# A change to a kernel

A Trainium2 kernel in Tile. Each change is traced through the code before it is run; then its result is given, and at the end why.

## The inputs

From the reference program:

~~~python
D_MODEL = 1024
BATCH = 1
SEQ = 512
DEPTH = 2
DEC_BATCH = 1
DEC_SEQ = 256
PAST_LEN = 128
GRID_W = 64
D_FF = 2816
N_MOD = 9
LRU_W = 384
LRU_BLOCKS = 6
LRU_BS = LRU_W // LRU_BLOCKS
LRU_C = 8.0
CONV_W = 4
RWKV_HEADS = 4
RWKV_HD = 64
RWKV_W = RWKV_HEADS * RWKV_HD
W_LORA = 64
A_LORA = 64
G_LORA = 128
RWKV_IN = 3 * RWKV_W + W_LORA + A_LORA + G_LORA
ATT_HEADS = 6
ATT_KV = 2
ATT_G = ATT_HEADS // ATT_KV
ATT_HD = 64
ATT_Q = ATT_HEADS * ATT_HD
ATT_KVW = ATT_KV * ATT_HD
Q_BLOCK = 128
ROPE_THETA = 10000.0
ROPE_PAIRS = ATT_HD // 4
D_MIX = LRU_W + RWKV_W + ATT_Q
D_IN = 2 * LRU_W + RWKV_IN + ATT_Q + 2 * ATT_KVW
NORM_EPS = 1e-6
GN_EPS = 64e-5
kernel_name = "hybrid_bidir_hymba_encoder"
~~~

The reference program's inputs, by name, type and shape:

~~~text
x_prompt: float32 [1, 512, 1024]
x_sample: float32 [1, 256, 1024]
c_prompt: float32 [1, 1024]
c_sample: float32 [1, 1024]
w_ada: float32 [2, 1024, 9216]
b_ada: float32 [2, 9216]
norm_g: float32 [2, 3, 1024]
ffn_w_in: float32 [2, 2, 1024, 5632]
ffn_w_out: float32 [2, 2, 2816, 1024]
w_mix_in: float32 [2, 1024, 2432]
w_mix_out: float32 [2, 1024, 1024]
lru_conv_w: float32 [2, 4, 384]
lru_conv_b: float32 [2, 384]
lru_w_gate_a: float32 [2, 2, 6, 64, 64]
lru_b_gate_a: float32 [2, 2, 384]
lru_w_gate_x: float32 [2, 2, 6, 64, 64]
lru_b_gate_x: float32 [2, 2, 384]
lru_lambda: float32 [2, 2, 384]
rwkv_mu: float32 [2, 1024]
rwkv_w_up: float32 [2, 2, 64, 256]
rwkv_w0: float32 [2, 2, 256]
rwkv_a_up: float32 [2, 64, 256]
rwkv_a0: float32 [2, 2, 256]
rwkv_g_up: float32 [2, 128, 256]
rwkv_k_k: float32 [2, 256]
rwkv_k_a: float32 [2, 256]
rwkv_r_k: float32 [2, 4, 64]
rwkv_ln_g: float32 [2, 256]
rwkv_ln_b: float32 [2, 256]
attn_q_norm: float32 [2, 64]
attn_k_norm: float32 [2, 64]
~~~

## The kernel

This version passes the check below. Parts that the changes do not touch are left out, as marked.

~~~python
from contextlib import ExitStack
import concourse.bass as bass
import concourse.tile as tile
from concourse import mybir
from concourse._compat import with_exitstack
F32 = mybir.dt.float32
F32R = mybir.dt.float32r
I32 = mybir.dt.int32
AF = mybir.ActivationFunctionType
ALU = mybir.AluOpType
AX = mybir.AxisListType
DM = 1024
KD = 8
SP, SS = 512, 256
T = SP + SS
SEQS = ((0, SP), (SP, SS))
DEPTH = 2
NF = 22
GROUPS = ((0, 6), (6, 6), (12, 5), (17, 5))
NORM_EPS = 1e-6
GN_EPS = 64e-5
EV = (1, 2)
DEC = 0.6065306597126334
SHUF = [i ^ 16 for i in range(32)]
P_BADA, P_NG, P_CW, P_CB, P_BA, P_BX, P_LAM = 0, 72, 96, 108, 111, 117, 123
P_MU, P_W0, P_A0, P_KK, P_KA, P_RK, P_LG, P_LB, P_QN, P_KN = 129, 137, 141, 145, 147, 149, 151, 153, 155, 156
NPRM = 157
C_ID, C_BLK, C_ONE, C_SMF, C_SMB, C_M1F, C_M1B, C_LVF, C_LVB, C_B2 = 0, 128, 256, 384, 512, 640, 672, 704, 832, 960
NCST = 962
NSLOT = (19, 19)
MAGIC = float(0x5F3759DF)
SLACK = 0.6
LOOK = 1
NW = (4, 2)
class Thread:
    def __init__(self, gen, dense, prio):
        self.gen, self.dense, self.prio = gen, dense, prio
        self.ready, self.cond, self.done = 0.0, None, False
class Sched:
    def __init__(self, ratio):
        self.t, self.threads, self.ratio, self.debt = 0.0, [], ratio, 0.0
    def spawn(self, gen, dense=False, prio=0):
        th = Thread(gen, dense, prio)
        th.ready = self.t
        self.threads.append(th)
        return th
    def step(self, th):
        try:
            r = next(th.gen)
        except StopIteration:
            th.done = True
            self.threads.remove(th)
            return
        th.cond = None
        if callable(r):
            th.cond = r
        else:
            th.ready = self.t + r
    def run(self):
        while self.threads:
            act = [th for th in self.threads if th.cond is None or th.cond()]
            assert act, "stuck"
            now = [th for th in act if th.ready <= self.t + 1e-9]
            if not now:
                self.t = min(th.ready for th in act)
                continue
            dn = sorted((th for th in now if th.dense), key=lambda h: (h.prio() if callable(h.prio) else h.prio, h.ready))
            sn = sorted((th for th in now if not th.dense), key=lambda h: (h.prio() if callable(h.prio) else h.prio, h.ready))
            t0 = self.t
            if sn and (self.debt <= SLACK or not dn):
                self.step(sn[0])
                self.debt += (self.t - t0) * self.ratio
            else:
                self.step(dn[0])
                self.debt = max(0.0, self.debt - (self.t - t0))
class Seq:
    def __init__(self, i):
        self.i = i
        self.o, self.n = SEQS[i]
        self.nch = self.n // 64
        self.nt = self.n // 128
@with_exitstack
def trunk_kernel(ctx, tc, xT, cT, wada, wfi, wfo, wmi, wmo, prm, gatew, loraw, cst, rope, scanm, outT, dbg=None):
    nc = tc.nc
    V, A, G, PE = nc.vector, nc.scalar, nc.gpsimd, nc.tensor
    sch = Sched(1.0)
    const = ctx.enter_context(tc.tile_pool(name="const", bufs=1))
    wsp = ctx.enter_context(tc.tile_pool(name="wsp", bufs=NW[0]))
    wraw = ctx.enter_context(tc.tile_pool(name="wraw", bufs=NW[1]))
    adap = ctx.enter_context(tc.tile_pool(name="ada", bufs=2))
    sl = [ctx.enter_context(tc.tile_pool(name=f"slots{i}", bufs=NSLOT[i])) for i in range(2)]
    sm = ctx.enter_context(tc.tile_pool(name="small", bufs=5))
    tiny = ctx.enter_context(tc.tile_pool(name="tiny", bufs=8))
    psd = ctx.enter_context(tc.tile_pool(name="psd", bufs=4, space=bass.MemoryType.PSUM))
    pss = ctx.enter_context(tc.tile_pool(name="pss", bufs=4, space=bass.MemoryType.PSUM))
    dram = ctx.enter_context(tc.tile_pool(name="dram", bufs=1, space=bass.MemoryType.DRAM))
    def slot(q, name, w=None, dt=F32):
        return sl[q.i].tile([128, 2, w or q.n], dt, name=name, tag="s")
    def dbank(n=512, name="db"):
        return psd.tile([128, n], F32, name=name, tag="d")
    def sbank(n=512, name="sb"):
        return pss.tile([128, n], F32, name=name, tag="m")
    def small(w, name="m"):
        t = sm.tile([128, SP + 4], F32, name=name, tag="m")
        return t[:, 0:w]
    def tn(w, name="t"):
        return tiny.tile([128, w], F32, name=name, tag="t")
    def dump(name, q, ap):
        if dbg is not None and name in dbg:
            nc.sync.dma_start(out=dbg[name][:, q.o:q.o + q.n], in_=ap)
    def mm(out, lhsT, rhs, start=True, stop=True):
        PE.matmul(out, lhsT, rhs, start=start, stop=stop, skip_group_check=True)
        k, m, n = lhsT.shape[0], lhsT.shape[-1], rhs.shape[-1]
        if rhs.dtype == F32R:
            sch.t += (n / 2.4 if n >= 256 else 213) * 1e-3
        else:
            conc = 1.0
            if m <= 32:
                conc = 4.0
            elif m <= 64:
                conc = 2.0
            sch.t += max(4 * max(n, m) / 2.4 / conc, 33.0) * 1e-3
    def trp(out, src, idn):
        PE.transpose(out, src, idn)
        sch.t += 0.11
    cs = const.tile([128, NCST], F32, name="cs")
# ... lines 127 to 134 left out
    eye32 = const.tile([128, 32], F32, name="eye32")
    for q in range(4):
        G.tensor_copy(eye32[32 * q:32 * q + 32, :], ident[32 * q:32 * q + 32, 32 * q:32 * q + 32])
    cc = const.tile([128, KD, 2], F32, name="cc")
    nc.sync.dma_start(out=cc, in_=cT)
    sc = const.tile([128, KD, 32], F32, name="sc")
    G.memset(sc, 0.0)
    th_c = const.tile([128, KD, 2], F32, name="th_c")
    A.activation(out=th_c, in_=cc, func=AF.Tanh, scale=0.5)
    V.scalar_tensor_tensor(out=th_c, in0=th_c, scalar=1.0, in1=cc, op0=ALU.add, op1=ALU.mult)
    V.tensor_scalar(sc[:, :, 0:2], th_c, 0.5, None, ALU.mult)
    pr = [const.tile([128, NPRM], F32, name=f"pr{l}") for l in range(DEPTH)]
    nc.sync.dma_start(out=pr[0], in_=prm[0])
    def new_x(q):
        q.xd = [slot(q, f"x{k}") for k in range(4)]
        q.x = [q.xd[k // 2][:, k % 2, :] for k in range(KD)]
    PS, SS_ = Seq(0), Seq(1)
    for q in (PS, SS_):
        new_x(q)
        q.osp = [dram.tile([3, 128, 2, q.n], F32, name=f"osp{q.i}{l}") for l in range(DEPTH)]
        q.xsp = [dram.tile([4, 128, 2, q.n], F32, name=f"xsp{q.i}{l}") for l in range(DEPTH)]
# ... lines 156 to 158 left out
    rp = const.tile([128, 2, SP], F32, name="rp")
    smk = const.tile([128, SP], F32, name="smk")
    gw = const.tile([128, 12, 64], F32, name="gw")
    lw = const.tile([128, 768], F32, name="lw")
    modT = [const.tile([128, 9, KD, 2], F32, name=f"mod{l}") for l in range(DEPTH)]
    scl = [const.tile([128, 3, KD, 2], F32, name=f"scl{l}") for l in range(DEPTH)]
    gat = [const.tile([128, 3, KD, 2], F32, name=f"gat{l}") for l in range(DEPTH)]
    mods_done = set()
    def ada(l, m, lat):
        ps = sbank(256, name="adaps")
        for k in range(KD):
            for jj in range(2):
                u = adap.tile([128, 512], F32, name="adaw", tag="adaw")
                nc.sync.dma_start(out=u, in_=wada[l * 9 + m, k][:, jj * 512:jj * 512 + 512])
                for j in range(2):
                    r = 64 * jj + 32 * j
                    mm(ps[r:r + 32, :], sc[:, k, :], u[:, j * 256:j * 256 + 256], start=(k == 0), stop=(k == KD - 1))
                yield lat
        t = small(256, name="adat")
        V.transpose(out=t, in_=ps)
        V.tensor_tensor(out=modT[l][:, m], in0=t.rearrange("p (a s) -> p a s", s=32)[:, :, 0:2],
                        in1=pr[l][:, P_BADA + m * 8:P_BADA + m * 8 + 8].unsqueeze(2).to_broadcast([128, KD, 2]), op=ALU.add)
        i, w = divmod(m, 3)
        if w == 1:
            V.scalar_tensor_tensor(out=scl[l][:, i], in0=modT[l][:, m], scalar=1.0,
                                   in1=pr[l][:, P_NG + i * 8:P_NG + i * 8 + 8].unsqueeze(2).to_broadcast([128, KD, 2]),
                                   op0=ALU.add, op1=ALU.mult)
        if w == 2:
            V.tensor_scalar(gat[l][:, i], modT[l][:, m], 1.0 if i == 1 else 0.25, None, ALU.mult)
        mods_done.add((l, m))
    def ada_rest():
        for l in range(DEPTH):
            for m in (1, 0, 2, 4, 3, 5, 7, 6, 8):
                if (l, m) not in mods_done:
                    yield from ada(l, m, 2.0)
    def wload(src, n):
        raw = wraw.tile([128, 1024], F32, name="wr", tag="wr")[:, :n]
        nc.sync.dma_start(out=raw, in_=src)
        hi = wsp.tile([128, 1024], F32R, name="wh", tag="wh")
        lo = wsp.tile([128, 1024], F32R, name="wl", tag="wl")
        A.activation(out=hi[:, :n], in_=raw, func=AF.Copy)
        V.tensor_tensor(out=lo[:, :n], in0=raw, in1=hi[:, :n].bitcast(F32), op=ALU.subtract)
        return hi, lo
    def weight_list():
        for l in range(DEPTH):
            for fi in range(2):
                if fi == 1:
                    for mt in range(19):
                        yield wmi[l, mt], 1024
                    for m in range(8):
                        yield wmo[l, m], 1024
                prev = None
                for f0, nf in GROUPS:
                    for p in range(f0, f0 + nf):
                        yield wfi[l, fi, 2 * p], 1024
                        yield wfi[l, fi, 2 * p + 1], 1024
                        if prev is not None:
                            for m in range(8):
                                yield wfo[l, fi, m, :, prev[0] * 128:(prev[0] + prev[1]) * 128], prev[1] * 128
                            prev = None
                    prev = (f0, nf)
                for m in range(8):
                    yield wfo[l, fi, m, :, prev[0] * 128:(prev[0] + prev[1]) * 128], prev[1] * 128
    def wget(q):
        while len(q.wq) < LOOK + 1:
            nx = next(q.wl, None)
            if nx is None:
                break
            q.wq.append(wload(*nx))
        return q.wq.pop(0)
    def mm3(out, w, xs, every):
        wh, wl = w
        nk = len(xs)
        for q, (xh, xl) in enumerate(xs):
            for i, (a, b) in enumerate(((wh, xh), (wh, xl), (wl, xh))):
                mm(out, a[:, q * 128:q * 128 + 128], b, start=(q == 0 and i == 0), stop=(q == nk - 1 and i == 2))
            if q % every == every - 1:
                yield 0.0
    def split(hi, lo, src):
        A.activation(out=hi, in_=src, func=AF.Copy)
        V.tensor_tensor(out=lo, in0=src, in1=hi.bitcast(F32), op=ALU.subtract)
    def rsqrt(out, v, n):
        sh = tiny.tile([128, n], I32, name="sh", tag="t")
        V.tensor_scalar(sh, v.bitcast(I32), 1, None, ALU.logical_shift_right)
        y = tn(n, name="y0")
        V.tensor_scalar(y.bitcast(I32), sh, -1.0, MAGIC, ALU.mult, ALU.add)
        t = tn(n, name="nt")
        for k in range(3):
            V.tensor_tensor(out=t, in0=y, in1=y, op=ALU.mult)
            V.scalar_tensor_tensor(out=t, in0=t, scalar=-0.5, in1=v, op0=ALU.mult, op1=ALU.mult)
            V.scalar_tensor_tensor(out=out if k == 2 else y, in0=t, scalar=1.5, in1=y, op0=ALU.add, op1=ALU.mult)
    def bc_rsqrt(ps, n, mul, add, clamp=None):
        nb = n // 32
        tT = small(n, name="tT")
        V.transpose(out=tT, in_=ps)
# ... lines 254 to 262 left out
        V.transpose(out=rB.rearrange("p (b i) -> p b i", i=32), in_=y.unsqueeze(2).to_broadcast([128, nb, 32]))
        return rB
    def pair(q, name):
        t = slot(q, name, dt=F32R)
        return t[:, 0, :], t[:, 1, :]
    class Norm:
        def __init__(self, q, l, i):
            self.q, self.l, self.i = q, l, i
            self.acc = None
        def add(self, m):
            q = self.q
            if m == 0:
                self.acc = slot(q, "acc")[:, 0, :]
                A.activation(out=self.acc, in_=q.x[0], func=AF.Square)
                return
            s = small(q.n, name="sq")
            A.activation(out=s, in_=q.x[m], func=AF.Square)
            (V if m == 7 else G).tensor_tensor(out=self.acc, in0=self.acc, in1=s, op=ALU.add)
        def finish(self):
            q, l, i = self.q, self.l, self.i
            ps = sbank(q.n, name="ssp")
            mm(ps, ones, self.acc)
            rB = bc_rsqrt(ps, q.n, 1.0 / DM, NORM_EPS)
            self.x = []
            for k in range(KD):
                xh, xl = pair(q, "xn")
                t = small(q.n, name="nx")
                V.tensor_tensor(out=t, in0=q.x[k], in1=rB, op=ALU.mult)
                V.tensor_scalar(t, t, scl[l][:, i, k, q.i:q.i + 1], modT[l][:, 3 * i, k, q.i:q.i + 1], ALU.mult, ALU.add)
                split(xh, xl, t)
                self.x.append((xh, xl))
            return self.x
    def out_proj(q, l, i, xs, nrm, every):
        for m in range(8):
            w = wget(q)
            ps = dbank(q.n, name="ops")
            yield from mm3(ps, w, xs, every)
            V.scalar_tensor_tensor(out=q.x[m], in0=ps, scalar=gat[l][:, i, m, q.i:q.i + 1], in1=q.x[m], op0=ALU.mult, op1=ALU.add)
            if nrm is not None:
                nrm.add(m)
    def ffn(q, l, i, xs, nrm):
        ev = EV[q.i]
        pend = None
        for gi, (f0, nf) in enumerate(GROUPS):
            at = []
            for p in range(f0, f0 + nf):
                wg = wget(q)
                if q.i == 0:
                    pg, pu = dbank(name="pg"), dbank(name="pu")
                else:
                    pb = dbank(name="pb")
                    pg, pu = pb[:, 0:SS], pb[:, SS:2 * SS]
                yield from mm3(pg, wg, xs, ev)
                wu = wget(q)
                yield from mm3(pu, wu, xs, ev)
                s0 = small(q.n, name="sg")
                A.activation(out=s0, in_=pg, func=AF.Tanh, scale=0.5)
                V.scalar_tensor_tensor(out=s0, in0=s0, scalar=1.0, in1=pg, op0=ALU.add, op1=ALU.mult)
                V.tensor_tensor(out=s0, in0=s0, in1=pu, op=ALU.mult)
                ah, al = pair(q, "an")
                split(ah, al, s0)
                at.append((ah, al))
                if pend is not None:
                    yield from pend
                    pend = None
            last = gi == len(GROUPS) - 1
            pend = out_proj(q, l, i, at, nrm if last else None, ev)
        yield from pend
    prm_d = {}
    def prep_params(l):
        p = pr[l]
        d = {}
        d["mu1"] = const.tile([128, 8], F32, name=f"mu1_{l}")
        G.tensor_scalar(d["mu1"], p[:, P_MU:P_MU + 8], -1.0, 1.0, ALU.mult, ALU.add)
        d["muh"] = const.tile([128, 8], F32, name=f"muh_{l}")
        G.tensor_scalar(d["muh"], p[:, P_MU:P_MU + 8], 0.5, None, ALU.mult)
        d["ka1"] = const.tile([128, 2], F32, name=f"ka1_{l}")
        G.tensor_scalar(d["ka1"], p[:, P_KA:P_KA + 2], -0.5, 1.0, ALU.mult, ALU.add)
        d["kah"] = const.tile([128, 2], F32, name=f"kah_{l}")
        G.tensor_scalar(d["kah"], p[:, P_KA:P_KA + 2], 0.5, None, ALU.mult)
        d["bh"] = const.tile([128, 12], F32, name=f"bh_{l}")
        G.tensor_scalar(d["bh"], p[:, P_BA:P_BA + 12], 0.5, None, ALU.mult)
        d["wah"] = const.tile([128, 8], F32, name=f"wah_{l}")
# ... lines 346 to 348 left out
        A.activation(out=ab, in_=lam, func=AF.Abs)
        e = tn(6, name="e")
        A.activation(out=e, in_=ab, func=AF.Exp, scale=-1.0)
        e2 = tn(6, name="e2")
        V.tensor_scalar(e2, e, 2.0, None, ALU.add)
        V.reciprocal(out=e2, in_=e2)
        s = tn(6, name="s_")
        V.tensor_tensor(out=s, in0=e, in1=e2, op=ALU.mult)
        s2 = tn(6, name="s2")
        V.tensor_tensor(out=s2, in0=s, in1=s, op=ALU.mult)
# ... lines 359 to 362 left out
        V.scalar_tensor_tensor(out=u, in0=u, scalar=1.0, in1=s, op0=ALU.add, op1=ALU.mult)
        r = tn(6, name="r_")
        V.tensor_scalar(r, lam, -1.0, 0.0, ALU.mult, ALU.max)
        d["sp8"] = const.tile([128, 6], F32, name=f"sp8_{l}")
        V.scalar_tensor_tensor(out=d["sp8"], in0=u, scalar=2.0, in1=r, op0=ALU.mult, op1=ALU.add)
        V.tensor_scalar(d["sp8"], d["sp8"], 4.0, None, ALU.mult)
        d["sn8"] = const.tile([128, 6], F32, name=f"sn8_{l}")
        V.tensor_scalar(d["sn8"], d["sp8"], -1.0, None, ALU.mult)
        prm_d[l] = d
    def rope_apply(q, src, name):
        n = q.n
        rot = slot(q, "rot")
        V.stream_shuffle(out=rot.rearrange("p a n -> p (a n)"), in_=src.rearrange("p a n -> p (a n)"), mask=SHUF)
        dst = slot(q, name)
        G.tensor_tensor(out=dst, in0=src, in1=rp[:, 0, 0:n].unsqueeze(1).to_broadcast([128, 2, n]), op=ALU.mult)
        V.tensor_tensor(out=rot, in0=rot, in1=rp[:, 1, 0:n].unsqueeze(1).to_broadcast([128, 2, n]), op=ALU.mult)
        V.tensor_tensor(out=dst, in0=dst, in1=rot, op=ALU.add)
        return dst
    def mix_in(q, l, xs, M):
        p, d_, n = pr[l], prm_d[l], q.n
        M.sq, M.qs, M.xc, M.gy, M.f = [], [], [], [], []
        for mt in range(19):
            w = wget(q)
            ps = dbank(n, name="mip")
            yield from mm3(ps, w, xs, EV[q.i])
            if mt < 4:
                if mt % 2 == 0:
                    s, g = slot(q, "sqz"), slot(q, "qg")
                e = mt % 2
                A.activation(out=s[:, e, :], in_=ps, func=AF.Square)
                c = P_QN if mt < 3 else P_KN
                V.tensor_scalar(g[:, e, :], ps, p[:, c:c + 1], None, ALU.mult)
                M.sq.append(s[:, e, :])
                if e == 1:
                    r = rope_apply(q, g, "qr")
                    M.qs += [r[:, 0, :], r[:, 1, :]]
            elif mt == 4:
                M.vf = small(n, name="vf")
                A.activation(out=M.vf, in_=ps, func=AF.Copy)
                M.stage = 1
            elif mt < 8:
                c = mt - 5
                zp = small(n + 3, name="zp")
                G.memset(zp[:, 0:2], 0.0)
                G.memset(zp[:, n + 2:n + 3], 0.0)
                A.activation(out=zp[:, 2:2 + n], in_=ps, func=AF.Copy)
                if c % 2 == 0:
                    xd = slot(q, "xc")
                xc = xd[:, c % 2, :]
                cw = P_CW + c * 4
                V.tensor_scalar(xc, zp[:, 0:n], p[:, cw:cw + 1], p[:, P_CB + c:P_CB + c + 1], ALU.mult, ALU.add)
                for j in range(1, 4):
                    V.scalar_tensor_tensor(out=xc, in0=zp[:, j:j + n], scalar=p[:, cw + j:cw + j + 1], in1=xc,
                                           op0=ALU.mult, op1=ALU.add)
                M.xc.append(xc)
            elif mt < 11:
                c = mt - 8
                if c == 0:
                    gd = [xd, slot(q, "gy")]
                gy = gd[0][:, 1, :] if c == 0 else gd[1][:, c - 1, :]
                yv, y2 = small(n, name="yv"), small(n, name="y2")
                A.activation(out=yv, in_=ps, func=AF.Copy)
                A.activation(out=y2, in_=ps, func=AF.Square)
                V.scalar_tensor_tensor(out=y2, in0=y2, scalar=1.0 / 0.044715, in1=yv, op0=ALU.add, op1=ALU.mult)
                A.activation(out=y2, in_=y2, func=AF.Tanh, scale=0.7978845608028654 * 0.044715)
                V.scalar_tensor_tensor(out=gy, in0=y2, scalar=1.0, in1=yv, op0=ALU.add, op1=ALU.mult)
                M.gy.append(gy)
                M.stage = 2 if mt == 10 else 1
            else:
                i = mt - 11
                zp = small(n + 2, name="zr")
                G.memset(zp[:, 0:1], 0.0)
                G.memset(zp[:, n + 1:n + 2], 0.0)
                if i % 2 == 0:
                    fd = slot(q, "f")
                ft = fd[:, i % 2, :]
                A.activation(out=zp[:, 1:1 + n], in_=ps, func=AF.Copy)
# ... lines 440 to 445 left out
                if i == 7:
                    A.activation(out=ft, in_=ft, func=AF.Tanh, scale=0.5)
                    V.tensor_scalar(ft, ft, 0.5, 0.5, ALU.mult, ALU.add)
                M.f.append(ft)
        M.stage = 3
    def attention(q, l, M):
        n, nt = q.n, q.nt
        yield lambda: M.stage >= 1
        yield 4.0
        rps = sbank(3 * nt * 2, name="rqps")
        for j in range(3):
            for t in range(nt):
                mm(rps[:, (j * nt + t) * 2:(j * nt + t) * 2 + 2], M.sq[j][:, t * 128:t * 128 + 128], blk2)
        rv = tn(6 * nt, name="rv")
        V.tensor_scalar(rv, rps, 1.0 / 64, NORM_EPS, ALU.mult, ALU.add)
        rq = sm.tile([128, 24], F32, name="rq", tag="rq", bufs=2)
        rqv = rq[:, 0:6 * nt]
        rsqrt(rqv, rv, 6 * nt)
        V.tensor_scalar(rqv, rqv, 0.125, None, ALU.mult)
        kr = M.qs[3]
        kp = sbank(n, name="kss")
        mm(kp, blk, M.sq[3])
        rB = bc_rsqrt(kp, n, 1.0 / 64, NORM_EPS)
        V.tensor_tensor(out=kr, in0=kr, in1=rB, op=ALU.mult)
        vp = sbank(n, name="vtp")
        for t in range(nt):
            trp(vp[:, t * 128:t * 128 + 128], M.vf[:, t * 128:t * 128 + 128], ident)
        M.od = [slot(q, "oa"), slot(q, "oa")]
        M.oa = [M.od[0][:, 0, :], M.od[0][:, 1, :], M.od[1][:, 0, :]]
        vt = M.od[1][:, 1, :]
        A.activation(out=vt, in_=vp, func=AF.Copy)
        M.sq = M.vf = None
        yield 4.0
        units = [(j, qt, hh) for j in range(3) for qt in range(nt) for hh in range(2)]
        st = {}
        def stA(u):
            j, qt, hh = units[u]
            b0, c0 = 64 * hh, qt * 128
            S = sbank(n, name="S")
            mm(S, M.qs[j][b0:b0 + 64, c0:c0 + 128], kr[b0:b0 + 64, :])
            mx = tn(1, name="mx")
            V.tensor_reduce(out=mx, in_=S, axis=AX.X, op=ALU.max)
# ... lines 488 to 491 left out
            ssum = tn(1, name="ssum")
            A.activation(out=Pm, in_=S, func=AF.Exp, bias=nb, scale=rq[:, c:c + 1], accum_out=ssum)
            ri = tn(1, name="ri")
            V.reciprocal(out=ri, in_=ssum)
            V.tensor_scalar(Pm, Pm, ri, None, ALU.mult)
            st[u] = Pm
        def stB(u):
            Pm = st[u]
            ptp = sbank(n, name="ptp")
            for kt in range(nt):
                trp(ptp[:, kt * 128:kt * 128 + 128], Pm[:, kt * 128:kt * 128 + 128], ident)
            PT = small(n, name="PT")
            A.activation(out=PT, in_=ptp, func=AF.Copy)
            st[u] = PT
        def stC(u):
            j, qt, hh = units[u]
            b0, c0 = 64 * hh, qt * 128
            if hh == 0:
                st["o"] = sbank(128, name="avp")
            o = st["o"]
            PT = st.pop(u)
            for kt in range(nt):
                mm(o[b0:b0 + 64, :], vt[:, kt * 128 + b0:kt * 128 + b0 + 64], PT[:, kt * 128:kt * 128 + 128],
                   start=(kt == 0), stop=(kt == nt - 1))
            if hh == 1:
                A.activation(out=M.oa[j][:, c0:c0 + 128], in_=o, func=AF.Copy)
# ... lines 518 to 526 left out
    def lru(q, l, M):
        p, d_, n = pr[l], prm_d[l], q.n
        yield lambda: M.stage >= 2
        yield 3.0
        M.ol = []
        for c in range(3):
            xc = M.xc[c]
            th_r, th_i = slot(q, "gr"), slot(q, "gi")
            for d in range(2):
                for t, g in enumerate((th_r, th_i)):
                    ps = sbank(n, name="gps")
                    for b in (0, 64):
                        mm(ps[b:b + 64, :], gw[b:b + 64, (d * 2 + t) * 3 + c, :], xc[b:b + 64, :])
                    bc = t * 6 + d * 3 + c
                    A.activation(out=g[:, d, :], in_=ps, func=AF.Tanh, bias=d_["bh"][:, bc:bc + 1], scale=0.5)
                yield 0.0
            a = slot(q, "a")
            V.scalar_tensor_tensor(out=th_i, in0=th_i, scalar=1.0, in1=xc.unsqueeze(1).to_broadcast([128, 2, n]),
                                   op0=ALU.add, op1=ALU.mult)
            for d in range(2):
                kn, kp = (d_[z][:, d * 3 + c:d * 3 + c + 1] for z in ("sn8", "sp8"))
                A.activation(out=a[:, d, :], in_=th_r[:, d, :], func=AF.Exp, bias=kn, scale=kn)
                A.activation(out=th_r[:, d, :], in_=th_r[:, d, :], func=AF.Tanh, bias=kp, scale=kp)
            for d in range(2):
                a2 = small(n, name="a2")
                G.tensor_tensor(out=a2, in0=a[:, d, :], in1=a[:, d, :], op=ALU.mult)
                V.scalar_tensor_tensor(out=th_r[:, d, :], in0=a2, scalar=1.0, in1=th_r[:, d, :], op0=ALU.add, op1=ALU.mult)
            A.activation(out=th_r, in_=th_r, func=AF.Sqrt, scale=0.25)
            V.tensor_tensor(out=th_i, in0=th_r, in1=th_i, op=ALU.mult)
            V.tensor_tensor_scan(out=th_r[:, 0, :], data0=a[:, 0, :], data1=th_i[:, 0, :], initial=0.0, op0=ALU.mult, op1=ALU.add)
            V.tensor_tensor_scan(out=th_r[:, 1, ::-1], data0=a[:, 1, ::-1], data1=th_i[:, 1, ::-1], initial=0.0,
                                 op0=ALU.mult, op1=ALU.add)
            if c % 2 == 0:
                od = slot(q, "ol")
                M.old = getattr(M, "old", []) + [od]
            o = od[:, c % 2, :]
            G.tensor_tensor(out=o, in0=th_r[:, 0, :], in1=th_r[:, 1, :], op=ALU.add)
            V.scalar_tensor_tensor(out=o, in0=o, scalar=0.5, in1=M.gy[c], op0=ALU.mult, op1=ALU.mult)
            M.ol.append(o)
            yield 5.0
    def c3(ap):
        return ap.rearrange("p (c t) -> p c t", t=64)
    def ch(t, c):
        return t[:, c * 64:c * 64 + 64]
    def tr64(out, src, b):
        mm(out, src, ident[b:b + 64, b:b + 64])
    def rwkv_pair(q, l, hp, M):
        p, n, nch = pr[l], q.n, q.nch
# ... lines 575 to 577 left out
        NC2 = 2 * nch
        kb = slot(q, "kb")
        kk, bon = kb[:, 0, :], kb[:, 1, :]
        V.tensor_scalar(kk, k, p[:, P_KK + hp:P_KK + hp + 1], None, ALU.mult)
        ksq = small(n, name="ksq")
        A.activation(out=ksq, in_=kk, func=AF.Square)
        V.scalar_tensor_tensor(out=bon, in0=r, scalar=p[:, P_RK + hp:P_RK + hp + 1], in1=k, op0=ALU.mult, op1=ALU.mult)
        cs_, at_ = slot(q, "csum"), slot(q, "aa")
        for d in range(2):
            q4 = d * 2 + hp
            up = sbank(n, name="up")
            mm(up, lw[0:64, d * 256 + hp * 128:d * 256 + hp * 128 + 128], wa[0:64, :])
            A.activation(out=cs_[:, d, :], in_=up, func=AF.Tanh, bias=d_["wah"][:, q4:q4 + 1], scale=0.5)
        ap = sbank(n, name="ap")
# ... lines 592 to 597 left out
        V.tensor_tensor_scan(out=cu[:, 0, :], data0=smk[:, 0:n], data1=cs_[:, 0, :], initial=0.0, op0=ALU.mult, op1=ALU.add)
        V.tensor_tensor_scan(out=cu[:, 1, ::-1], data0=smk[:, 0:n], data1=cs_[:, 1, ::-1], initial=0.0, op0=ALU.mult, op1=ALU.add)
        Pt = sl[q.i].tile([128, 2, nch, 65], F32, name="Pt", tag="s")
        G.memset(Pt[:, 0, :, 0:1], 1.0)
        G.memset(Pt[:, 1, :, 64:65], 1.0)
        A.activation(out=Pt[:, 0, :, 1:65], in_=c3(cu[:, 0, :]), func=AF.Exp, scale=-0.5 * DEC)
        A.activation(out=Pt[:, 1, :, 0:64], in_=c3(cu[:, 1, :]), func=AF.Exp, scale=-0.5 * DEC)
        A.activation(out=cu, in_=cu, func=AF.Exp, scale=0.5 * DEC)
        yield 2.0
        kp = sbank(n, name="kkp")
        mm(kp, blk, ksq)
        rB = bc_rsqrt(kp, n, None, None, clamp=1e-24)
        V.tensor_tensor(out=kk, in0=kk, in1=rB, op=ALU.mult)
        bp = sbank(n, name="bp")
        mm(bp, blk, bon)
        V.tensor_tensor(out=bon, in0=v, in1=bp, op=ALU.mult)
        PC = sm.tile([128, 2, nch], F32, name="PC", tag="PC", bufs=2)
        G.tensor_copy(PC[:, 0, :], Pt[:, 0, :, 64])
        G.tensor_copy(PC[:, 1, :], Pt[:, 1, :, 0])
        At, Rt, Bt, Kt = (slot(q, z) for z in ("At", "Rt", "Bt", "Kt"))
        for d in range(2):
            i1, pv = ((1, 0), (0, 1))[d]
            V.scalar_tensor_tensor(out=c3(At[:, d, :]), in0=c3(kk), scalar=-1.0, in1=Pt[:, d, :, pv:pv + 64], op0=ALU.mult, op1=ALU.mult)
            G.tensor_tensor(out=c3(Rt[:, d, :]), in0=c3(r), in1=Pt[:, d, :, i1:i1 + 64], op=ALU.mult)
        V.scalar_tensor_tensor(out=Bt, in0=at_, scalar=1.0, in1=kk.unsqueeze(1).to_broadcast([128, 2, n]), op0=ALU.add, op1=ALU.mult)
        V.scalar_tensor_tensor(out=Bt, in0=Bt, scalar=0.5, in1=cu, op0=ALU.mult, op1=ALU.mult)
        V.tensor_scalar(at_, at_, d_["kah"][:, hp:hp + 1], d_["ka1"][:, hp:hp + 1], ALU.mult, ALU.add)
        G.tensor_tensor(out=at_, in0=at_, in1=k.unsqueeze(1).to_broadcast([128, 2, n]), op=ALU.mult)
        V.tensor_tensor(out=Kt, in0=at_, in1=cu, op=ALU.mult)
        yield 10.0 if q.i == 0 else 7.0
        def fl(t):
            return t.rearrange("p a n -> p (a n)")
        Af, Rf, Bf, Kf = fl(At), fl(Rt), fl(Bt), fl(Kt)
        nbk = 1 if 2 * n <= 512 else 2
        gpb = NC2 // nbk
        wb = gpb * 64
        def dsplit(t, e):
            return fl(t)[:, e * wb:e * wb + wb]
        SC = [[None, None], [None, None]]
        for h in range(2):
            b, nb = 64 * h, 64 - 64 * h
            for i, t in enumerate((Af, Rf)):
                z = slot(q, "SC")
                for e in range(nbk):
                    ps = sbank(wb, name="scps")
                    for c in range(gpb):
                        g = e * gpb + c
                        mm(ch(ps, c)[b:b + 64], ch(Bf, g)[b:b + 64], ch(t, g)[b:b + 64])
                        mm(ch(ps, c)[nb:nb + 64], ch(Kf, g)[b:b + 64], ch(t, g)[b:b + 64])
                    for d in range(2) if nbk == 1 else (e,):
                        o = d * n - e * wb
                        V.tensor_tensor(out=c3(z[:, d, :]), in0=c3(ps[:, o:o + n]),
# ... lines 650 to 652 left out
        BT, SAV = [], []
# ... lines 654 to 665 left out
        ps = sbank(n, name="vtps")
# ... lines 667 to 676 left out
        def blks():
            for h in range(2):
                for b in range(2):
                    z = 64 * h + 32 * b
                    yield h, b, slice(z, z + 32), slice(32 * b, 32 * b + 32)
        def mtile(name):
            return sm.tile([128, NC2, 32], F32, name=name, tag=f"xi{q.i}", bufs=4)
        def t32(ps):
            return ps.rearrange("p (c t) -> p c t", t=32)
        def flat(x):
            return x.rearrange("p c t -> p (c t)")
        XT, X, Y = mtile("XT"), mtile("X"), mtile("Y")
# ... lines 689 to 693 left out
        V.transpose(out=flat(X), in_=flat(XT))
# ... lines 695 to 715 left out
        ps = sbank(NC2 * 32, name="yps")
# ... lines 717 to 732 left out
        ps = sbank(NC2 * 32, name="dps")
# ... lines 734 to 748 left out
        for i in range(nch):
            gs = (i, NC2 - 1 - i)
            sel = slice(i, NC2 - i, NC2 - 1 - 2 * i)
            if i > 0:
# ... lines 753 to 756 left out
                zt = sm.tile([128, 2, 64], F32, name="zt", tag="zt", bufs=3)
# ... lines 758 to 773 left out
            if i > 0:
                spt = sm.tile([128, 2, 64], F32, name="spt", tag="spt", bufs=3)
# ... lines 776 to 805 left out
        V.tensor_reduce(out=st, in_=c3(yp), axis=AX.X, op=ALU.add)
        V.tensor_scalar(st, st, 1.0 / 64, None, ALU.mult)
        V.tensor_tensor(out=y3, in0=c3(yp), in1=st.unsqueeze(2).to_broadcast([128, nch, 64]), op=ALU.subtract)
        ys = small(n, name="ys")
        A.activation(out=ys, in_=yt, func=AF.Square)
        va = tn(nch, name="va")
        V.tensor_reduce(out=va, in_=c3(ys), axis=AX.X, op=ALU.add)
# ... lines 813 to 815 left out
        V.tensor_tensor(out=y3, in0=y3, in1=rs.unsqueeze(2).to_broadcast([128, nch, 64]), op=ALU.mult)
# ... lines 817 to 822 left out
        A.activation(out=yf, in_=yp, func=AF.Identity, bias=p[:, P_LB + hp:P_LB + hp + 1], scale=p[:, P_LG + hp:P_LG + hp + 1])
# ... lines 824 to 826 left out
        V.tensor_tensor(out=yf, in0=yf, in1=gp, op=ALU.mult)
# ... lines 828 to 831 left out
    def chainp(*gs):
        for g in gs:
            yield from g
    def layer_thread(q, th):
        P0 = q.i == 0
        def prio(v):
            th[q.i].prio = v
# ... lines 839 to 843 left out
        for m in range(KD):
            nrm.add(m)
        xs = nrm.finish()
        yield 0.0
        for l in range(DEPTH):
            n2 = Norm(q, l, 1)
            prio(1 if P0 else 2)
            yield from ffn(q, l, 0, xs, n2)
            if P0:
                pst[0] = l
            if l not in prm_d:
                prep_params(l)
                nc.sync.dma_start(out=gw, in_=gatew[l])
                nc.sync.dma_start(out=lw, in_=loraw[l])
                if l == 0:
                    nc.sync.dma_start(out=rp, in_=rope)
                    nc.sync.dma_start(out=smk, in_=scanm)
            yield lambda: (l, 3) in mods_done and (l, 4) in mods_done
            prio(0)
            yield 1.5
            xs = n2.finish()
            for k in range(4):
                nc.sync.dma_start(out=q.xsp[l][k], in_=q.xd[k])
            q.x = q.xd = None
            yield 6.0
            M = Mix()
            M.stage, M.orw = 0, []
            tl = [sch.spawn(attention(q, l, M)), sch.spawn(lru(q, l, M))]
            yield from mix_in(q, l, xs, M)
            xs = None
            n2.x = None
            yield lambda: all(t.done for t in tl)
            dump(f"att{l}", q, M.oa[0])
            dump(f"lru{l}", q, M.ol[0])
            nc.sync.dma_start(out=q.osp[l][0], in_=M.old[0])
            nc.sync.dma_start(out=q.osp[l][1][:, 0, :], in_=M.old[1][:, 0, :])
            nc.sync.dma_start(out=q.osp[l][1][:, 1, :], in_=M.oa[0])
            nc.sync.dma_start(out=q.osp[l][2][:, 0, :], in_=M.oa[1])
            nc.sync.dma_start(out=q.osp[l][2][:, 1, :], in_=M.oa[2])
            M.ol = M.oa = M.od = M.old = None
            def pairs():
                for hp in range(2):
                    yield from rwkv_pair(q, l, hp, M)
            tr = [sch.spawn(pairs())]
            yield lambda: all(t.done for t in tr)
            dump(f"rwkv{l}", q, M.orw[0])
            yield lambda: (l, 5) in mods_done
            yield 3.0
            new_x(q)
            for k in range(4):
                nc.sync.dma_start(out=q.xd[k], in_=q.xsp[l][k])
            xo = []
            od = []
            for k in range(3):
                od.append(slot(q, "ol"))
                nc.sync.dma_start(out=od[k], in_=q.osp[l][k])
            for t in [od[k // 2][:, k % 2, :] for k in range(6)] + M.orw:
                xh, xl = pair(q, "xo")
                split(xh, xl, t)
                xo.append((xh, xl))
            M = None
            n3 = Norm(q, l, 2)
            yield from out_proj(q, l, 1, xo, n3, EV[q.i])
            yield lambda: (l, 6) in mods_done and (l, 7) in mods_done
            yield 1.5
            xs = n3.finish()
            for k in range(KD):
                dump(f"xm{l}{k}", q, q.x[k])
            yield 6.0
            n1 = Norm(q, l + 1, 0) if l + 1 < DEPTH else None
            prio(3 if P0 else (lambda l=l: 2 if pst[0] > l else 4))
            yield lambda: (l, 8) in mods_done
            yield from ffn(q, l, 2, xs, n1)
            if n1 is not None:
                yield lambda: (l + 1, 0) in mods_done and (l + 1, 1) in mods_done
                prio(1 if P0 else 2)
                yield 1.5
                xs = n1.finish()
                yield 6.0
        for k in range(KD):
            nc.sync.dma_start(out=outT[k][:, q.o:q.o + q.n], in_=q.x[k])
    with tc.manual_schedule(engines={mybir.EngineType.PE}):
        for g in (ada(0, 1, 0.0), ada(0, 0, 0.0)):
            for _ in g:
                pass
        for q in (PS, SS_):
            q.wl, q.wq = weight_list(), []
        th = {}
        th[0] = sch.spawn(layer_thread(PS, th), dense=True, prio=1)
        th[1] = sch.spawn(layer_thread(SS_, th), dense=True, prio=2)
        sch.spawn(ada_rest(), prio=-1)
        sch.run()
# ... lines 936 to 952 left out
        same = r // (2 * b) == q // (2 * b)
# ... lines 954 to 971 left out
def _layout(i):
    import numpy as np
    f = {k: np.asarray(v) for k, v in i.items()}
    L = DEPTH
# ... lines 976 to 989 left out
    wmo = f["w_mix_out"][:, rows].reshape(L, KD, 128, 8, 128).transpose(0, 3, 2, 1, 4).reshape(L, 8, 128, 1024)
    def cm(a):
        return a.reshape(a.shape[0], -1, 128).transpose(0, 2, 1)
    pr = np.concatenate([
# ... lines 994 to 998 left out
        np.tile(f["attn_q_norm"], (1, 2))[:, :, None], np.tile(f["attn_k_norm"], (1, 2))[:, :, None],
# ... lines 1000 to 1014 left out
_ORDER = ["xT", "cT", "wada", "wfi", "wfo", "wmi", "wmo", "prm", "gatew", "loraw", "cst", "rope", "scanm"]
def kernel(**inputs):
# ... lines 1017 to 1024 left out
    for name in _ORDER:
        a = lay[name]
        arrays[f"in_{name}_dram"] = a
        args.append(nc.dram_tensor(f"in_{name}_dram", a.shape, _mybir.dt.from_np(a.dtype), kind="ExternalInput").ap())
    args.append(nc.dram_tensor("out_0_dram", (KD, 128, T), F32, kind="ExternalOutput").ap())
# ... lines 1030 to 1035 left out
~~~

## The check

Each version is built for the chip and then run in the instruction-level simulator with its race detector on. The run must end, and the outputs must be finite and agree with the reference within bounds. A version can fail by a data race, a semaphore race, a deadlock, NaN or inf, wrong values, a read of memory that it has not written, or a refusal by the build. The simulator fills memory that was never written with NaN and refuses most reads of bytes that still belong to an earlier tile. Tile gives a tile its slot at its first write; tiles of one tag take their slots in the order in which the code first writes them, while other ready work may be reordered; a deadlock over slots is found when the kernel is built.

## Change 1, to the kernel above

~~~diff
--- before.py
+++ after.py
@@ -30,8 +30,11 @@
 NSLOT = (19, 19)
 MAGIC = float(0x5F3759DF)
 SLACK = 0.6
-LOOK = 1
-NW = (4, 2)
+LOOK = 2
+LF = 1.0
+LA = 0.0
+NW = 8
+NR = 4
 class Thread:
     def __init__(self, gen, dense, prio):
         self.gen, self.dense, self.prio = gen, dense, prio
@@ -55,7 +58,7 @@
         if callable(r):
             th.cond = r
         else:
-            th.ready = self.t + r
+            th.ready = self.t + (r * LF + LA if r > 0 else 0.0)
     def run(self):
         while self.threads:
             act = [th for th in self.threads if th.cond is None or th.cond()]
@@ -85,8 +88,7 @@
     V, A, G, PE = nc.vector, nc.scalar, nc.gpsimd, nc.tensor
     sch = Sched(1.0)
     const = ctx.enter_context(tc.tile_pool(name="const", bufs=1))
-    wsp = ctx.enter_context(tc.tile_pool(name="wsp", bufs=NW[0]))
-    wraw = ctx.enter_context(tc.tile_pool(name="wraw", bufs=NW[1]))
+    wsp = ctx.enter_context(tc.tile_pool(name="wsp", bufs=NW))
     adap = ctx.enter_context(tc.tile_pool(name="ada", bufs=2))
     sl = [ctx.enter_context(tc.tile_pool(name=f"slots{i}", bufs=NSLOT[i])) for i in range(2)]
     sm = ctx.enter_context(tc.tile_pool(name="small", bufs=5))
@@ -191,34 +193,40 @@
             for m in (1, 0, 2, 4, 3, 5, 7, 6, 8):
                 if (l, m) not in mods_done:
                     yield from ada(l, m, 2.0)
+    def wtile(dt, name):
+        return wsp.tile([128, 512], dt, name=name, tag=name)
     def wload(src, n):
-        raw = wraw.tile([128, 1024], F32, name="wr", tag="wr")[:, :n]
+        raw = wsp.tile([128, 512], F32, name="wr", tag="wr", bufs=NR)[:, :n]
         nc.sync.dma_start(out=raw, in_=src)
-        hi = wsp.tile([128, 1024], F32R, name="wh", tag="wh")
-        lo = wsp.tile([128, 1024], F32R, name="wl", tag="wl")
+        hi, lo = wtile(F32R, "wh"), wtile(F32R, "wl")
         A.activation(out=hi[:, :n], in_=raw, func=AF.Copy)
         V.tensor_tensor(out=lo[:, :n], in0=raw, in1=hi[:, :n].bitcast(F32), op=ALU.subtract)
         return hi, lo
-    def weight_list():
+    def weight_units():
         for l in range(DEPTH):
             for fi in range(2):
                 if fi == 1:
                     for mt in range(19):
-                        yield wmi[l, mt], 1024
+                        yield wmi[l, mt]
                     for m in range(8):
-                        yield wmo[l, m], 1024
+                        yield wmo[l, m]
                 prev = None
                 for f0, nf in GROUPS:
                     for p in range(f0, f0 + nf):
-                        yield wfi[l, fi, 2 * p], 1024
-                        yield wfi[l, fi, 2 * p + 1], 1024
+                        yield wfi[l, fi, 2 * p]
+                        yield wfi[l, fi, 2 * p + 1]
                         if prev is not None:
                             for m in range(8):
-                                yield wfo[l, fi, m, :, prev[0] * 128:(prev[0] + prev[1]) * 128], prev[1] * 128
+                                yield wfo[l, fi, m, :, prev[0] * 128:(prev[0] + prev[1]) * 128]
                             prev = None
                     prev = (f0, nf)
                 for m in range(8):
-                    yield wfo[l, fi, m, :, prev[0] * 128:(prev[0] + prev[1]) * 128], prev[1] * 128
+                    yield wfo[l, fi, m, :, prev[0] * 128:(prev[0] + prev[1]) * 128]
+    def weight_list():
+        for u in weight_units():
+            n = u.shape[-1]
+            for c in range(0, n, 512):
+                yield u[:, c:min(c + 512, n)], min(512, n - c)
     def wget(q):
         while len(q.wq) < LOOK + 1:
             nx = next(q.wl, None)
@@ -226,13 +234,15 @@
                 break
             q.wq.append(wload(*nx))
         return q.wq.pop(0)
-    def mm3(out, w, xs, every):
-        wh, wl = w
+    def mm3(out, q, xs, every):
         nk = len(xs)
-        for q, (xh, xl) in enumerate(xs):
+        for k, (xh, xl) in enumerate(xs):
+            if k % 4 == 0:
+                wh, wl = wget(q)
+            c = (k % 4) * 128
             for i, (a, b) in enumerate(((wh, xh), (wh, xl), (wl, xh))):
-                mm(out, a[:, q * 128:q * 128 + 128], b, start=(q == 0 and i == 0), stop=(q == nk - 1 and i == 2))
-            if q % every == every - 1:
+                mm(out, a[:, c:c + 128], b, start=(k == 0 and i == 0), stop=(k == nk - 1 and i == 2))
+            if k % every == every - 1:
                 yield 0.0
     def split(hi, lo, src):
         A.activation(out=hi, in_=src, func=AF.Copy)
@@ -294,9 +304,8 @@
             return self.x
     def out_proj(q, l, i, xs, nrm, every):
         for m in range(8):
-            w = wget(q)
             ps = dbank(q.n, name="ops")
-            yield from mm3(ps, w, xs, every)
+            yield from mm3(ps, q, xs, every)
             V.scalar_tensor_tensor(out=q.x[m], in0=ps, scalar=gat[l][:, i, m, q.i:q.i + 1], in1=q.x[m], op0=ALU.mult, op1=ALU.add)
             if nrm is not None:
                 nrm.add(m)
@@ -306,15 +315,13 @@
         for gi, (f0, nf) in enumerate(GROUPS):
             at = []
             for p in range(f0, f0 + nf):
-                wg = wget(q)
                 if q.i == 0:
                     pg, pu = dbank(name="pg"), dbank(name="pu")
                 else:
                     pb = dbank(name="pb")
                     pg, pu = pb[:, 0:SS], pb[:, SS:2 * SS]
-                yield from mm3(pg, wg, xs, ev)
-                wu = wget(q)
-                yield from mm3(pu, wu, xs, ev)
+                yield from mm3(pg, q, xs, ev)
+                yield from mm3(pu, q, xs, ev)
                 s0 = small(q.n, name="sg")
                 A.activation(out=s0, in_=pg, func=AF.Tanh, scale=0.5)
                 V.scalar_tensor_tensor(out=s0, in0=s0, scalar=1.0, in1=pg, op0=ALU.add, op1=ALU.mult)
@@ -382,9 +389,8 @@
         p, d_, n = pr[l], prm_d[l], q.n
         M.sq, M.qs, M.xc, M.gy, M.f = [], [], [], [], []
         for mt in range(19):
-            w = wget(q)
             ps = dbank(n, name="mip")
-            yield from mm3(ps, w, xs, EV[q.i])
+            yield from mm3(ps, q, xs, EV[q.i])
             if mt < 4:
                 if mt % 2 == 0:
                     s, g = slot(q, "sqz"), slot(q, "qg")
@@ -922,7 +928,7 @@
                 yield 6.0
         for k in range(KD):
             nc.sync.dma_start(out=outT[k][:, q.o:q.o + q.n], in_=q.x[k])
-    with tc.manual_schedule(engines={mybir.EngineType.PE}):
+    with tc.manual_schedule(engines={mybir.EngineType.PE, mybir.EngineType.DVE, mybir.EngineType.Activation, mybir.EngineType.Pool}):
         for g in (ada(0, 1, 0.0), ada(0, 0, 0.0)):
             for _ in g:
                 pass
~~~

### Trace

1. Hunks in order.
- Constants: `LOOK` 1→2, new `LF`, `LA`, `NW = 8`, `NR = 4`.
- `Sched.step`: a numeric yield becomes `r * LF + LA`.
- Pools: `wraw` is removed and `wsp` has `bufs=NW`.
- `wtile`, `wload`: tiles of [128,512], tags `wh`, `wl`, `wr`.
- `weight_units`/`weight_list`: each unit is cut into pieces of at most 512 columns.
- `mm3`: takes the Seq and calls `wget` at every fourth k.
- `out_proj`, `ffn`, `mix_in`: the outer `wget` calls are gone.
- `manual_schedule`: DVE, Activation and Pool join PE.

2. Scheduler. With `LF = 1.0` and `LA = 0.0`, `r * LF + LA` is r for r > 0, and 0.0 yields 0.0. A callable is taken by the earlier branch. The values 0.0, 1.5, 2.0 and 6.0 are unchanged. The added matmul time per step is also unchanged, so threads interleave as before. Only the weight loads move in the emission.

3. Space. Before: `wh` and `wl` at 4 x 4096 B each = 32768 B, and `wr` at 2 x 4096 = 8192 B. After: `wh` and `wl` at 8 x 2048 B each = 32768 B, and `wr` at 4 x 2048 = 8192 B. The sum is 40960 B both times, so there is no growth.

4. Do the weight pieces arrive where `mm3` wants them? A 1024-column unit gives c = 0 and 512, two pieces of 512. `mm3` with nk=8 fetches at k=0 and k=4, with offsets 0, 128, 256, 384 each time. A group of 6 has 768 columns: pieces 512 and 256; k=4 and 5 use c=0 and 128, ending at 256. A group of 5 has 640: pieces 512 and 128; k=4 uses 0:128. The slice `min(c + 512, n)` agrees with `min(512, n - c)`. No column beyond n is read, so unwritten tail columns of `hi` and `lo` stay untouched.

5. Consumption order. In `ffn` the order is gate, up, then the pending `out_proj` after the first p of the next group. `weight_units` yields 2p, 2p+1, then eight `wfo` units when `prev` is set. Generators are lazy, so `pend` fetches only when driven. In the mixer `out_proj`, `xo` has six entries plus `M.orw`; one per hp, two, gives 8 and matches `wmo` with 1024. After group 3 the last `pend` takes 640 columns. The stream stays aligned for both layers.

6. Names. In `mm3` the parameter `q` is the Seq, and the loop variable was renamed to `k`, so `wget(q)` receives the Seq. `wh, wl` are set at k=0 before their first read. Start is k=0, i=0 and stop is k=nk-1, i=2, hence one opening matmul per `mm3` call, as before. For SS, `pg` and `pu` share a bank, but group `pg` is finished before `pu` starts, so clearing the bits does not hurt; the PSUM page says only bits are cleared, not data.

7. Weight slots. After a pop a Seq holds 2 queued pieces and 1 in use. At the next `wget` the used piece has had all its matmuls emitted, and one new piece is written: 3 live. The other Seq may be stopped mid-piece with 3. That is 6 of 8. At the first `wget` three raw pieces are loaded in a row, then each is read by ACT and DVE before the next `wload`; four raw slots hold. PE order requires no later matmul to free a slot.

8. Are the splits safe? The ACT writes `hi`, then DVE reads `hi` and `raw` and writes `lo`, all into SBUF. Dependencies between engines are traced from the tiles, and a fixed order does not remove semaphores. Matmul reads F32R tiles written by these engines, as in the old form. No new race appears.

9. Manual order on DVE, ACT and Pool. Can an instruction that waits for a slot now stand ahead of the one that frees it? Formerly ready work could go around it. Now, where the releasing read comes later on the waiting engine or depends on an instruction that does, the number of tiles live in emission order must fit each tag.

10. Slots in `ffn`, tag `s`, 19: x 4, `xn` 8, six `an` of the last group and the first of the next: 4 + 8 + 7 = 19. The pending `out_proj` then frees six before the second `an`. In the last `pend`, `xn` is dead, so `acc` has room. It fits exactly.

11. Slots in the mixer. Long-lived are `xn` 8, `qr` 2, `oa` 2, two `xc` tiles, `gy` 1 and one `f`: 16. The lru pass c=0 adds `gr`, `gi`, `a`: 19. At its `ol`, `gi` and `a` have had their last read. For c=1 with `ol` 1: 8+2+2+2+1+1+1+2 = 19, and the last read of the first `xc` tile, the `th_i` product, comes before `a` is written, so again 19. A second `f` (mt=13) landing inside c=1 would make 20, and two `f` with c=2 give 8+2+2+1+1+2+1+3 = 20 unless attention has finished with the first `qr`.

12. Timing of that overlap. A PS unit mt costs 24 x 0.213 = 5.1 us of dense time. With sparse work sharing equally, mt=13 finishes about 30 us after stage 2, and c=1 starts roughly 18 to 20 us after it. The first `qr` is last read once units with j=1 are done; attention started near mt=5 and needs about 1.7 us of PE time per unit, 24 units, so by c=2 it is plausibly past j=1. The yields of its loop are left out, so no certain overflow follows.

13. Tag `m` in `small`, 5 buffers. Across yields are held `vf`, the Pm and PT of attention, and `ksq`; within a step two at a time, such as `yv` and `y2`, or `rB` and `nx`. Vf ends before the units begin. Two held plus two in a step is 4. The attention loop and `bc_rsqrt` are partly left out, so overlap of both sequences stays open.

14. PSUM under fixed order. `pss` has 4 banks; of attention's own banks only `avp` visibly crosses a step, and PE already ran in program order. Bank allocation has the same emission order as before. In `psd`, PS uses two and SS one at a time. Nothing new blocks PE.

15. Weighing. Arithmetic, alignment, space and weight slots close. The riskiest new thing is the fixed order on ACT and DVE with tag `s` at 19; in `ffn` the emission of `pend` directly after the first `an` closes it, while the mixer is tight but not shown to overflow. The forecast is a pass, with a build-time deadlock over slots as the main alternative.

Verdict before the run: it passes the check (chance of passing: 62 in 100).

### Result

The version deadlocked.

~~~text
DeadlockException: Deadlock detected!
Tile wr_22247 (needed by I-22248, InstDMACopy from kernel.py::200) is waiting for a slot of tag 'wr' (without tag= or offset=, a tile's tag is its name) of pool 'wsp' (bufs=4); all of that tag's slots are held by wr_22034, wr_22076, wr_22135, wr_22195.
Tile f_22027 (needed by I-22029, InstTensorScalarPtr from kernel.py::446) is waiting for a slot of tag 's' of pool 'slots0' (bufs=19); all of that tag's slots are held by f_21827, gi_22012, gr_22011, gy_21537, oa_21294, oa_21295, ol_21918, qr_21068, qr_21154, xc_21301, xc_21447, xn_20828, xn_20834, xn_20840, xn_20846, xn_20852, xn_20858, xn_20864, xn_20870.
Tile gps_22089 (needed by I-22090, InstMatmult from kernel.py::114) is waiting for a slot of tag 'm' of pool 'pss' (bufs=4); all of that tag's slots are held by S_22046, avp_22058, gps_22085, ptp_22063.
If the tiles on a line above must be live at the same time, raise bufs= for their tag or give some of them another tag.
  line 1036, in kernel: with _tile.TileContext(nc) as tc:
~~~

## Trying a fix

Step 11 found it: `f_22027`, the second `f`, arrives inside the c=1 pass, the twentieth tile against 19 held in `slots0`. Fixed DVE order keeps the freeing reads behind it; the `wr` and `gps` waits follow. A repair must delay later `f` tiles, which needs no space.

~~~diff
--- before.py
+++ after.py
@@ -390,4 +390,6 @@
         M.sq, M.qs, M.xc, M.gy, M.f = [], [], [], [], []
         for mt in range(19):
+            if mt in (13, 15):
+                yield lambda z=(mt - 9) // 2: len(getattr(M, "ol", ())) >= z
             ps = dbank(n, name="mip")
             yield from mm3(ps, q, xs, EV[q.i])
~~~

The second `f` now follows lru pass c=1 and the third follows c=2, for both Seqs. Counts in emission order are at most 19 in c=0, c=1 and c=2, and 18 afterwards. The lru thread never waits for later units, so the gates open. The moved order may expose a shortage in tag `m` with its 5 buffers, or in the left-out rwkv lines, which keeps the odds moderate. Chance of passing: 66 in 100.

The patched version passed the check.

The pass confirms that holding back the later `f` tiles ends the wait; no chip ran it, and neither gate was tested alone. The patch cures the fault with the fixed order kept. That `f_22027` waits on DVE is inferred: its writing line is left out. The gate before `dbank` also delays the matmuls of those units. A gate just before `slot(q, "f")` would not, but it would hold `zp` and the `dbank` tile across the wait, and it was not run. The "must" of the try is too strong: the message also offers a larger `bufs=` or another tag, which would need space and were not run either.

## Why change 1 failed

With an engine's order fixed, a blocked first write holds back every later instruction of that queue, so a tile whose releasing read comes later there cannot make room. This follows from slots being given at the first write and from the longer engine list of `manual_schedule`. Before the change only PE was fixed; ready DVE, ACT and Pool work could pass the blocked write and release tiles.

On a chip. The build stops while the instructions are being ordered, so no program exists and nothing reaches a chip.

The trace in hindsight. Step 11 had the fault in hand: "A second `f` (mt=13) landing inside c=1 would make 20". Step 12 let it go on a rough clock and "plausibly past j=1", and tested the `qr` release for c=2 although the overflow was at c=1. No printed line kept mt=13 out of c=1: `M.stage` gates only the starts of `attention` and `lru`, and no printed line of `mix_in` waited for `lru`. The patched version adds that wait.

Step 11's other sum is one too high. At c=2 the last read of the second `xc` tile, the `th_i` product, precedes the first write of `a`, so two `f` make 19, which the patched version allows.

Step 14's "Nothing new blocks PE" is false: the `pss` slots are freed by DVE and ACT reads, whose order is new. Step 7's four raw slots hold only while DVE and ACT move. Step 15 treated the lack of a proven overflow as a pass. The exact interleaving depends partly on left-out yields, but the missing guard was visible.

To carry over. When engines are added to a fixed-order schedule, count each tag's live tiles at the worst interleaving the generators' yields allow. Unless a printed condition excludes a count above `bufs`, check whether the releasing instruction comes later on the engine that waits, or depends on an instruction that does.
